# A change to a kernel

A Trainium2 kernel in raw Bass. Each change is traced through the code before it is run; then its result is given, and at the end why.

## The inputs

From the reference program:

~~~python
D_MODEL = 1024
BATCH = 1
SEQ = 256
DEPTH = 1
MIX_WIDTH = D_MODEL
N_MLSTM_HEADS = 4
MLSTM_HEAD_DIM = 128
MLSTM_WIDTH = N_MLSTM_HEADS * MLSTM_HEAD_DIM
N_SB_HEADS = 8
SB_HEAD_DIM = 64
SB_WIDTH = N_SB_HEADS * SB_HEAD_DIM
CONV_WIDTH = 4
MLSTM_CHUNK = 128
SB_BLOCK = 128
PROJ_WIDTH = 4 * MLSTM_WIDTH + 2 * N_MLSTM_HEADS + 3 * SB_WIDTH
PROJ_SPLITS = (2 * MLSTM_WIDTH, 3 * MLSTM_WIDTH, 4 * MLSTM_WIDTH,
               4 * MLSTM_WIDTH + N_MLSTM_HEADS, 4 * MLSTM_WIDTH + 2 * N_MLSTM_HEADS)
MEM_TOKENS = 256
N_XATTN_HEADS = 4
XATTN_HEAD_DIM = D_MODEL // N_XATTN_HEADS
PEER_HEADS = 8
PEER_N_KEYS = 128
PEER_N_EXPERTS = PEER_N_KEYS * PEER_N_KEYS
PEER_TOPK = 16
PEER_QUERY_DIM = 256
PEER_HALF = PEER_QUERY_DIM // 2
PEER_CHUNK = 128
EPS = 1e-6
DEPTH_2 = 2
N_META = 16
D_CONV = 512
CONV_A_WIDTH = 3
DN_HEADS = 4
DN_HEAD_DIM = 128
DN_DIM = DN_HEADS * DN_HEAD_DIM
DN_CONV_WIDTH = 4
DN_CHUNK = 64
D_MIX = D_CONV + DN_DIM
SWA_HEADS = 16
SWA_KV_HEADS = 4
def setup_inputs(seed=0):
    out = dict(first_inputs(seed))
    for name, value in second_inputs(seed + 1).items():
        if name != "x":
            out[name + "_2"] = value
    return out
def setup_inputs(seed=0):
    import zlib
    import numpy as np
    out = dict(_drawn_inputs(seed))
    spreads = {}
    factors = {'conv_b': 2.932,
     'igate_b': 64.0,
     'mlstm_norm_g': 3.519,
     'sb_norm_g': 3.438,
     'xattn_norm_g': 8.0,
     'mem_norm_g': 8.0,
     'ffn_norm_g': 7.608,
     'dn_norm_w_2': 3.315,
     'swa_q_norm_w_2': 8.0,
     'swa_k_norm_w_2': 8.0,
     'swa_sinks_2': 8.0}
    for name, (base, spread) in spreads.items():
        noise = np.random.default_rng([zlib.crc32(name.encode()), seed]).standard_normal(out[name].shape)
        drawn = base * np.exp(spread * noise) if base else spread * noise
        out[name] = __import__('jax').numpy.asarray(drawn.astype(out[name].dtype))
    for name, factor in factors.items():
        out[name] = (out[name] * factor).astype(out[name].dtype)
    return out
~~~

## The kernel

This version passes the check below. Parts that the changes do not touch are left out, as marked.

~~~python
from contextlib import ExitStack
import numpy as np
import concourse.bass as bass
from concourse import mybir
F32 = mybir.dt.float32
F32R = mybir.dt.float32r
U32 = mybir.dt.uint32
ALU = mybir.AluOpType
ACT = mybir.ActivationFunctionType
AX = mybir.AxisListType
P = 128
T1 = 256
T2 = 272
# ... lines 14 to 32 left out
    at, out = 0, {}
# ... lines 34 to 66 left out
        self.sems, self.marks, self.ends, self.e, self.sem, self.final = sems, {}, {}, None, None, False
# ... lines 68 to 71 left out
    def up(self, *key):
        assert self.marks.get(key, (self.sem,))[0] is self.sem
        self.n += 1
        self.marks[key] = (self.sem, self.n)
        self.ends[self.name] = (self.sem, self.n)
        return self.sem, 1
    def at(self, *key):
        return self.marks[key] if self.final else self.marks.get(key, (self.sem, 0))
    def now(self):
        return self.sem, self.n
    def end(self, name):
        return self.ends.get(name, (self.sem, 0)) if self.final else (self.sem, 0)
    def wait_ge(self, sem, value):
        if value and self.passed.get(sem.name, 0) < value:
            self.passed[sem.name] = value
            self.e.wait_ge(sem, value)
# ... lines 88 to 204 left out
def build(nc, d):
    top = ExitStack()
    with top:
        def sbuf(ctx, name, shape, dt=F32):
            return ctx.enter_context(nc.sbuf_tensor(name, shape, dt))
        def sem(name):
            return top.enter_context(nc.semaphore(name))
        T = Lane({s: sem(f"tensor_{s}") for s in STAGES})
        V = Lane({s: sem(f"vector_{s}") for s in STAGES})
        A = Lane({s: sem(f"scalar_{s}") for s in STAGES})
        G = Lane({s: sem(f"gpsimd_{s}") for s in STAGES})
# ... lines 216 to 228 left out
        B = [top.enter_context(nc.psum_tensor(f"bank{i}", [P, 512], F32)) for i in range(8)]
# ... lines 230 to 232 left out
        with ExitStack() as ph:
            gains = [sbuf(ph, f"row{q}", [P, NC, T1]) for q in range(2)]
# ... lines 235 to 246 left out
        with ExitStack() as ph:
            vtok = sbuf(ph, "vtok", [P, 2, 512])
            og = sbuf(ph, "og", [P, 4, T1])
            qs = sbuf(ph, "qs", [P, 4, T1])
            ks = sbuf(ph, "ks", [P, 4, T1])
# ... lines 252 to 258 stand in the diff
        with ExitStack() as ph:
            qT = sbuf(ph, "qT", [P, 8, T1])
            O = [[sbuf(ph, f"o0{q}", [P, NC, P], F32R) for q in range(2)]]
# ... lines 262 to 266 left out
        with ExitStack() as ph:
# ... lines 268 to 272 left out
            with ExitStack() as two:
                O.append([sbuf(two, f"o1{q}", [P, NC, P], F32R) for q in range(2)])
# ... lines 275 to 302 left out
        with ExitStack() as ph:
            ain = sbuf(ph, "ain", [P, 2, 2 + T2])
            cva = sbuf(ph, "cva", [P, 2, T2])
            qkv = sbuf(ph, "qkv", [P, 12, T2])
# ... lines 307 to 318 stand in the diff
                                   for name, dims, sq in (("AT", [4], True), ("QKD", [4], True),
                                                          ("Qm", [2, 4], True), ("XX", [2, 4], True),
# ... lines 321 to 346 left out
        s_con = sem("con_loaded")
# ... lines 348 to 353 left out
        def C(name, lo=0, hi=None):
            at, n = CCOL[name]
            return con[:, at + lo:at + (n if hi is None else hi)]
# ... lines 357 to 359 left out
        ident = C("ident")
        eps = C("eps")
        SINK = vec[:, VCOL["sinks"][0]:VCOL["sinks"][0] + 16]
# ... lines 363 to 368 stand in the diff
                                 stop=(stop and k == len(pairs) - 1), skip_group_check=True)
            return ins
        def tr(out, in_, n):
            return T.e.transpose(out, in_, ident[0:n, 0:n])
        def copyA(out, in_):
            return A.e.activation(out, in_, ACT.Copy, bias=0.0, scale=1.0)
        def act(out, in_, func, bias=0.0, scale=1.0, accum=None):
            if accum is None:
                return A.e.activation(out, in_, func, bias=bias, scale=scale)
            return A.e.activation(out, in_, func, bias=bias, scale=scale, accum_out=accum)
        def stt(out, a, s, b, op0, op1):
            return V.e.scalar_tensor_tensor(out=out, in0=a, scalar=s, in1=b, op0=op0, op1=op1)
        def ts(out, a, s1, op0, s2=None, op1=None):
            if op1 is None:
                return V.e.tensor_scalar(out, a, s1, None, op0)
            return V.e.tensor_scalar(out, a, s1, s2, op0, op1)
# ... lines 385 to 416 left out
        def split_vector(n):
            w = slab(n)
            V.wait_ge(*A.at("whi", n))
            V.e.tensor_tensor(low(n), w, high(n).bitcast(F32), ALU.subtract).then_inc(*V.up("wlo", n))
# ... lines 421 to 424 left out
        def split_half_vector(i):
            hs = slice(1024 * i, 1024 * i + 1024)
            V.wait_ge(*A.at("whi", 0, i))
            V.e.tensor_tensor(low(0)[:, hs], slab(0)[:, hs], high(0)[:, hs].bitcast(F32), ALU.subtract).then_inc(*V.up("wlo", 0, i))
# ... lines 429 to 487 left out
        def proj_tok(name, i, j, lhs, block, last, ready):
# ... lines 489 to 498 left out
            if last:
                T.marks["slab", n] = T.now()
        def gain_scalar(key, src, g, width, hi, c):
            act(hi[:, c, 0:width], src[:, c, 0:width], ACT.Copy, scale=vcol(g, c)).then_inc(*A.up(key, "hi", c))
        def square_scalar(key, src, width, c, sq=sqT):
            act(sq[:, c, 0:width], src[:, c, 0:width], ACT.Square).then_inc(*A.up(key, "sq", c))
        def root_scalar(key, width, bank, rs=rsb):
            A.wait_ge(*T.at(key, "sum"))
            act(rs[:, 0:width], bank[:, 0:width], ACT.Sqrt, bias=eps).then_inc(*A.up(key, "root"))
        def gain_vector(key, src, g, width, split, c):
            hi, lo = split
            V.wait_ge(*A.at(key, "hi", c))
            stt(lo[:, c, 0:width], src[:, c, 0:width], vcol(g, c), hi[:, c, 0:width].bitcast(F32),
                ALU.mult, ALU.subtract).then_inc(*V.up(key, "lo", c))
        def norm_of_vector(key, width, rs=rsb):
            V.wait_ge(*A.at(key, "root"))
            V.e.reciprocal(rs[:, 0:width], rs[:, 0:width]).then_inc(*V.up(key, "rs"))
# ... lines 516 to 520 left out
        def squares_gpsimd(key, width, sq=sqT):
# ... lines 522 to 527 left out
        def sum_tensor(key, width, bank, sq=sqT):
            T.wait_ge(*G.at(key, "acc"))
            mm(bank[:, 0:width], [(C("o1024"), sq[:, 0, 0:width])]).then_inc(*T.up(key, "sum"))
        def columns_tensor(key, blocks, bank, rs=rsb):
            T.wait_ge(*V.at(key, "rs"))
            for n, (s, ln) in enumerate(blocks):
                ins = mm(bank[0:ln, 300 + n:301 + n], [(rs[0:1, s:s + ln], C("ones")[0:1, 0:1])])
            ins.then_inc(*T.up(key, "col"))
        def scaled_vector(to, bank, key, width, rs=rsb, np_=P):
            V.wait_ge(*V.at(key, "rs"))
            return V.e.tensor_tensor(to, bank, rs[0:np_, 0:width], ALU.mult)
        def gate_pair(g, c):
            return g[:, :, :, :].rearrange("p a c h -> p (a c h)")[:, 4 * c:4 * c + 36]
        def by_gate(x):
            return x.unsqueeze(1).unsqueeze(3).to_broadcast([P, 2, 8, 4])
# ... lines 543 to 549 stand in the diff
        def lstm_bufs(h):
            ea, ex = (t384[2 * h], t384[2 * h + 1]) if h < 3 else after_conv
# ... lines 552 to 555 left out
        def mix1_sync():
# ... lines 557 to 565 left out
            S.e.dma_start(con[:, HEAD:NCON], d["con"][:, HEAD:NCON]).then_inc(s_con, 16)
            S.e.dma_start(gates2[:, :, :, :], d["gates2"][:, :, :, :]).then_inc(s_con, 16)
# ... lines 568 to 570 left out
        def mix1_tensor():
# ... lines 572 to 601 left out
            T.wait_ge(*V.at("mrow"))
            T.wait_ge(s_con, 32)
# ... lines 604 to 625 left out
        def mlstm_tensor(h, s):
            ea, ex, b0, b1 = lstm_bufs(h)
            if s == 0:
# ... lines 629 to 631 left out
                    T.wait_ge(*V.at("ev", "w_in", 1, 1))
                if h == 2:
# ... lines 634 to 640 stand in the diff
                if h == 0:
                    T.wait_ge(*V.at("ccol"))
# ... lines 643 to 646 left out
            elif s == 7:
# ... lines 648 to 652 left out
                mm(None, [(vtok[:, 0, hc], ea[:, 0:T1], b0[:, 0:T1]), (vtok[:, 1, hc], ea[:, T1:384], b0[:, P:T1])])
                mm(None, [(C("ones"), ea[:, 0:T1], b0[:, T1:512]), (C("ones"), ea[:, T1:384], b0[:, T1 + P:512])]).then_inc(*T.up("lN", h))
            elif s == 14:
                T.wait_ge(*A.at("lsq", h))
                mm(b1[:, 0:T1], [(C("o128"), ea[:, 0:T1])]).then_inc(*T.up("lR", h))
        def mlstm_vector(h, s):
            ea, ex, b0, b1 = lstm_bufs(h)
            e0 = ex[:, 0:T1]
            if s == 2:
                V.wait_ge(*T.at("mb", h))
                V.wait_ge(*V.at("ccol"))
                V.wait_ge(*A.at("qk", 7))
                stt(ea[:, 0:T1], b0[:, 0:T1], ccol[:, 0, h:h + 1], NMI[:, 0:T1], ALU.add, ALU.add).then_inc(*V.up("t0", h))
            elif s == 3:
                stt(ea[:, T1:384], b0[:, P:T1], ccol[:, 1, h:h + 1], NMI[:, T1:384], ALU.add, ALU.add).then_inc(*V.up("t1", h))
# ... lines 668 to 671 left out
            elif s == 8:
                V.wait_ge(*T.at("lN", h))
                V.wait_ge(*A.at("tx", h))
                V.e.tensor_tensor(e0, b0[:, T1:512], e0, ALU.max).then_inc(*V.up("m0", h))
            elif s == 9:
                V.wait_ge(*V.at("m0", h))
                stt(e0, b0[:, T1:512], -1.0, e0, ALU.mult, ALU.max).then_inc(*V.up("m1", h))
            elif s == 10:
                V.wait_ge(*V.at("m1", h))
                V.e.reciprocal(e0, e0).then_inc(*V.up("m2", h))
# ... lines 682 to 685 left out
            elif s == 12:
                V.wait_ge(*V.at("m3", h))
                V.e.tensor_tensor(e0, b0[:, 0:T1], e0, ALU.mult).then_inc(*V.up("num", h))
            elif s == 16:
                V.wait_ge(*A.at("lroot", h))
                V.e.reciprocal(ea[:, 0:T1], ea[:, 0:T1]).then_inc(*V.up("rroot", h))
                V.wait_ge(*V.now())
                stt(mixed[:, h, :], e0, vcol("ml_g", h), ea[:, 0:T1], ALU.mult, ALU.mult).then_inc(*V.up("mix", h))
        def mlstm_scalar(h, s):
            ea, ex, b0, b1 = lstm_bufs(h)
# ... lines 696 to 698 left out
            elif s == 5:
                A.wait_ge(*V.at("t1", h))
                act(ex[:, 0:T1], b0[:, T1:2 * T1], ACT.Exp).then_inc(*A.up("tx", h))
# ... lines 702 to 704 left out
            elif s == 15:
                A.wait_ge(*T.at("lR", h))
                act(ea[:, 0:T1], b1[:, 0:T1], ACT.Sqrt, bias=eps).then_inc(*A.up("lroot", h))
        def stick_tensor(h, s):
            a, z, b, p, lo, hi = stick_bufs(h)
            if s == 0:
# ... lines 711 to 723 left out
                mm(b[:, T1:384], [(ks[lo:hi, p, P:T1], qs[lo:hi, p, P:T1])]).then_inc(*T.up("sS", h))
            elif s == 6:
                T.wait_ge(*V.at("sp", h))
                mm(None, [(C("ltri"), a[:, 0:T1], b[:, 0:T1]), (C("ones"), a[:, T1:384], b[:, P:T1])])
                mm(b[:, T1:384], [(C("ltri"), a[:, T1:384])]).then_inc(*T.up("sC", h))
# ... lines 729 to 734 left out
            elif s == 13 and h % 2:
                T.wait_ge(*A.at("ssq", h))
                mm(b[:, 0:T1], [(C("bd64"), z[:, 0:T1])]).then_inc(*T.up("sR", h))
        def stick_vector(h, s):
            a, z, b, p, lo, hi = stick_bufs(h)
# ... lines 740 to 756 left out
            elif s == 7:
                V.wait_ge(*T.at("sC", h))
                V.e.tensor_tensor(a[:, :], z[:, :], b[:, 0:384], ALU.subtract).then_inc(*V.up("sz", h))
            elif s == 15 and h % 2:
                V.wait_ge(*A.at("sroot", h))
                V.wait_ge(*T.at("lS", p))
                V.e.reciprocal(z[:, 0:T1], z[:, 0:T1]).then_inc(*V.up("sroot", h))
                V.wait_ge(*V.now())
                stt(mixed[:, 4 + p, :], qs[:, p, :], vcol("sb_g", p), z[:, 0:T1], ALU.mult, ALU.mult).then_inc(*V.up("mix", 4 + p))
        def stick_scalar(h, s):
            a, z, b, p, lo, hi = stick_bufs(h)
            if s == 3:
                A.wait_ge(*V.at("za", h))
                act(a[:, :], a[:, :], ACT.Exp, scale=-1.0).then_inc(*A.up("se", h))
            elif s == 4:
                A.wait_ge(*A.at("se", h))
                act(a[:, :], a[:, :], ACT.Ln, bias=1.0).then_inc(*A.up("sln", h))
# ... lines 774 to 776 left out
            elif s == 10:
                A.wait_ge(*T.at("sO", h))
                copyA(qs[lo:hi, p, :], b[lo:hi, 0:T1]).then_inc(*A.up("so", h))
# ... lines 780 to 784 left out
            elif s == 14 and h % 2:
                A.wait_ge(*T.at("sR", h))
                act(z[:, 0:T1], b[:, 0:T1], ACT.Sqrt, bias=eps).then_inc(*A.up("sroot", h))
# ... lines 788 to 805 left out
        def tap1_scalar(c):
# ... lines 807 to 811 left out
            act(cacc[:, k, :], pre[:, k, 3:3 + T1], ACT.Copy, scale=vcol("conv_w", 4 * c + 3)).then_inc(*A.up("tap1", c))
        def silu1_scalar(c):
            A.wait_ge(*V.at("cv", c, 2))
            act(qk[:, c, :], cacc[:, c % 2, :], ACT.Silu, bias=vcol("conv_b", c)).then_inc(*A.up("qk", c))
# ... lines 816 to 821 left out
        def values1_scalar(i):
            A.wait_ge(*V.at("n1", "col"))
            for j in range(2):
                A.wait_ge(*T.at("pj", "w_in", i, j))
                act(vtok[:, j, (i - 4) * 256:(i - 4) * 256 + 256], pbank("w_in", i, j)[:, 0:256], ACT.Copy,
                    scale=rcol[:, j:j + 1]).then_inc(*A.up("ev", "w_in", i, j))
# ... lines 828 to 834 left out
        def mix1_vector():
# ... lines 836 to 859 left out
            V.e.tensor_tensor(tmp, b[32:36, 0:T1], rsb[32:36, 0:T1], ALU.mult).then_inc(*V.up("gate_raw", 1))
            V.wait_ge(*V.now())
            ts(li, li, vcol("ib", 0, 4), ALU.add).then_inc(*V.up("gate_rows", 0))
            ts(tmp, tmp, vcol("fb", 0, 4), ALU.add).then_inc(*V.up("gate_rows", 1))
            V.wait_ge(*V.now())
            stt(MR, tmp, -1.0, tmp, ALU.mult, ALU.max).then_inc(*V.up("fabs"))
# ... lines 866 to 877 left out
            ts(lf, tmp, -1.0, ALU.mult, s2=0.0, op1=ALU.max).then_inc(*V.up("fneg"))
            V.wait_ge(*V.now())
            V.e.tensor_tensor(lf, lf, MR, ALU.add).then_inc(*V.up("lf"))
            V.wait_ge(*V.now())
            V.wait_ge(s_con, 32)
            V.e.tensor_tensor_scan(Bc, one1, lf, 0.0, ALU.mult, ALU.subtract).then_inc(*V.up("Bc"))
            V.wait_ge(*V.now())
            V.e.tensor_tensor(cc, li, Bc, ALU.subtract).then_inc(*V.up("cc"))
            V.wait_ge(*V.at("cc"))
# ... lines 887 to 895 stand in the diff
            V.e.tensor_copy(ccol[:, :, :].rearrange("p a b -> p (a b)"), B[3][:, 0:8]).then_inc(*V.up("ccol"))
            for x in MIX:
# ... lines 898 to 918 left out
                if name == "w_in" and i < 12:
                    V.wait_ge(*T.at("pj", name, i, j))
                    to = (qs if i < 10 else ks)[:, 2 * (i % 2) + j, :]
                    scaled_vector(to, pbank(name, i, j)[:, 0:T1], "n1", T1).then_inc(*V.up("ev", name, i, j))
# ... lines 923 to 925 left out
        def mix1_scalar():
# ... lines 927 to 950 left out
            act(MR, MR, ACT.Exp, scale=-1.0).then_inc(*A.up("fexp"))
            A.wait_ge(*A.now())
            act(MR, MR, ACT.Ln, bias=1.0).then_inc(*A.up("fln"))
# ... lines 954 to 966 left out
            for x in MIX:
# ... lines 968 to 990 left out
                if name == "w_in" and i > 11:
                    A.wait_ge(*T.at("pj", name, i, j))
                    act(vs[:, j, (i - 12) * 256:(i - 12) * 256 + 256], pbank(name, i, j)[:, 0:256], ACT.Copy,
                        scale=rcol[:, j:j + 1]).then_inc(*A.up("ev", name, i, j))
                elif name == "wkv" and i > 3:
                    A.wait_ge(*V.at("nm", "col"))
                    A.wait_ge(*T.at("pj", name, i, j))
                    act(vtm[:, j, (i - 4) * 256:(i - 4) * 256 + 256], pbank(name, i, j)[:, 0:256], ACT.Copy,
# ... lines 999 to 1006 stand in the diff
        UWAS = {(0, 1): ("xl", 0, 0), (1, 1): ("xl", 1, 0), (2, 1): ("ev", "wq", 3, 0), (3, 1): ("ev", "wq", 3, 1)}
# ... lines 1008 to 1031 left out
        def unit_vector(h, n, s):
# ... lines 1033 to 1037 left out
            elif s == 2:
                V.wait_ge(*V.at("xm", h, n))
                ts(q[:, 1:2], q[:, 0:1], -1.0 / 16.0, ALU.mult).then_inc(*V.up("xn", h, n))
            elif s == 4:
                V.wait_ge(*A.at("xe", h, n))
                V.e.reciprocal(q[:, 3:4], q[:, 2:3]).then_inc(*V.up("xr", h, n))
            elif s == 5:
                V.wait_ge(*V.at("xr", h, n))
                e = eb[h + 4 * n]
                ts(e[:, :], e[:, :], q[:, 3:4], ALU.mult).then_inc(*V.up("xp", h, n))
# ... lines 1048 to 1050 left out
            elif s == 10:
                V.wait_ge(*A.at("xh", h, n))
                hi, lo = O[n]
                cs = slice(2 * h, 2 * h + 2)
                V.e.tensor_tensor(lo[:, cs, :], b[:, 0:T1].rearrange("p (a t) -> p a t", a=2), hi[:, cs, :].bitcast(F32),
                                  ALU.subtract).then_inc(*V.up("xl", h, n))
        def unit_scalar(h, n, s):
            b = B[UBANK[h, n]]
            if s == 3:
                q = xst[:, 2 * h + n, :]
                A.wait_ge(*V.at("xn", h, n))
                act(eb[h + 4 * n][:, :], b[:, 0:T1], ACT.Exp, bias=q[:, 1:2], scale=1.0 / 16.0, accum=q[:, 2:3]).then_inc(*A.up("xe", h, n))
# ... lines 1063 to 1067 left out
        def xat_tensor_item(x):
# ... lines 1069 to 1073 left out
            elif what == "nxs":
                T.wait_ge(*G.at("nx", "acc"))
                mm(B[2][:, 0:T1], [(C("o1024"), sqT[:, 0, 0:T1])]).then_inc(*T.up("nx", "sum"))
# ... lines 1077 to 1134 left out
        def xat_vector_item(x):
            what = x[0]
            if what == "mixp":
                c = x[1]
                V.wait_ge(*A.at("mixhi", c))
                V.e.tensor_tensor(MM[1][:, c, :], mixed[:, c, :], MM[0][:, c, :].bitcast(F32), ALU.subtract).then_inc(*V.up("mixlo", c))
# ... lines 1141 to 1155 left out
            elif what == "xg":
# ... lines 1157 to 1164 left out
                to = htok[:, n, half * 512:half * 512 + 512]
# ... lines 1166 to 1471 left out
        def peer_scalar_item(x):
            if x[0] == "parts":
                ahead(N_PQ + x[1], split_scalar)
            elif x[0] == "scp":
                h = x[1]
                A.wait_ge(*T.at("sc", h))
                for n in range(2):
                    act(sc[:, n, 2 * h:2 * h + 2, :].rearrange("p a b -> p (a b)"), B[2 + h % 2][:, n * 256:n * 256 + 256],
                        ACT.Copy, scale=rcol[:, n:n + 1]).then_inc(*A.up("sc", n, h))
# ... lines 1481 to 1489 left out
            elif x[0] == "v":
# ... lines 1491 to 1495 left out
                act(a_, a_, ACT.Gelu, scale=rcol[:, n:n + 1]).then_inc(*A.up("gelu", q))
                A.wait_ge(*A.at("gelu", q))
                A.wait_ge(*V.at("gat", n, e_ // 16))
                act(a_, a_, ACT.Copy, scale=gat[:, n, e_ // 16, e_ % 16:e_ % 16 + 1]).then_inc(*A.up("act", q))
# ... lines 1500 to 1502 left out
                act(dg[q % NDG][:, :], ident, ACT.Copy, scale=acts[:, n, e_:e_ + 1]).then_inc(*A.up("diag", q))
# ... lines 1504 to 1604 left out
        def fin_vector():
            V.stage("fin")
            for c in range(NC):
                V.wait_ge(*A.at("an0", "hi", c))
                stt(HH[1][:, c, 144:T2], XR[:, c, P:T1], gfa[:, c:c + 1], HH[0][:, c, 144:T2].bitcast(F32),
                    ALU.mult, ALU.subtract).then_inc(*V.up("an0", "lo", c))
# ... lines 1611 to 1613 left out
        def fin_scalar():
            A.stage("fin")
            for half in range(2):
                A.wait_ge(*V.at("peer_x", 1, half))
                for c in range(4 * half, 4 * half + 4):
                    act(HH[0][:, c, 144:T2], XR[:, c, P:T1], ACT.Copy, scale=gfa[:, c:c + 1]).then_inc(*A.up("an0", "hi", c))
# ... lines 1620 to 1625 left out
            act(rsb[:, 16:T2], B[3][:, 16:T2], ACT.Sqrt, bias=gfa[:, 8:9]).then_inc(*A.up("an0", "root_x"))
            act(rsb[:, 0:16], B[3][:, 0:16], ACT.Sqrt, bias=eps).then_inc(*A.up("an0", "root"))
            act(rsf, B[2][:, 16:T2], ACT.Sqrt, bias=eps).then_inc(*A.up("nf", "root"))
# ... lines 1629 to 1631 left out
        NL = [[i for i, q in enumerate(LEVELS) if q < ln] for _, ln in CHUNKS]
        CSTEPS = [9 + 4 * (len(x) - 1) for x in NL]
# ... lines 1634 to 1639 stand in the diff
        CBANK = [(B[6], B[7]), (B[2], B[3]), (B[4], B[5])]
        RBANK = [(None, B[3], B[4], B[5]), (B[6], B[7], B[2], B[3]), (B[4], B[5], None, B[6])]
# ... lines 1642 to 1653 left out
        def an_sums_tensor():
            T.wait_ge(*A.at("an0", "sq", 1))
            mm(B[2][:, 144:T2], [(C("o1024"), SQL[:, c, :]) for c in range(NC)])
            mm(B[3][:, 144:T2], [(gf2(c), SQL[:, c, :]) for c in range(NC)]).then_inc(*T.up("an0", "sum"))
        def mix2_tensor():
# ... lines 1659 to 1670 left out
            for x in MIX2:
# ... lines 1672 to 1677 left out
                elif x[0] == "dcols":
                    T.wait_ge(*V.at("decay", 2))
                    T.wait_ge(*A.at("nf", "root"))
                    for ci, (s, ln) in enumerate(CHUNKS):
                        ins = mm(B[3][0:ln, 4 * ci:4 * ci + 4], [(bd[:, s:s + ln], ident[0:4, 0:4])])
# ... lines 1683 to 1692 left out
        def out2_tensor(i, j):
# ... lines 1694 to 1702 left out
            if j == 3:
                T.marks["slab", n] = T.now()
# ... lines 1705 to 1712 left out
        def part2_vector(c):
            V.wait_ge(*A.at("m2hi", c))
            V.e.tensor_tensor(HH[1][:, c, :], sqT[:, c, :], HH[0][:, c, :].bitcast(F32), ALU.subtract).then_inc(*V.up("m2lo", c))
        def delta_tensor(what, h, s):
            if what == "unit":
                q, sq = h, (bbt, kbe)[h]
                bs, bb = B[2 + 3 * q], (B[3 + 3 * q], B[4 + 3 * q])
                if s == 1:
                    T.wait_ge(*A.at("nf", "root"))
                    T.wait_ge(*A.at("usq", q, 3))
                    mm(bs[0:4, 0:T2], [(C("selc", 4 * k, 4 * k + 4), sq[:, k, :]) for k in range(4)]).then_inc(*T.up("usum", q))
                elif 4 <= s <= 7:
                    k = s - 4
                    if k == 0:
                        T.wait_ge(*V.at("urs", q))
                        T.wait_ge(*V.at("dcols", 2))
                        T.wait_ge(*V.at("dtb"))
# ... lines 1730 to 1763 stand in the diff
                    x = qkv[:, base + k, :]
                    stt(x, x, float(128 ** -0.5) if q == 0 else 1.0, B[3 + 3 * q + k % 2][:, 0:T2], ALU.mult, ALU.mult).then_inc(*V.up("unit", q, k))
            elif what == "be" and s == 1:
                b = B[(6, 7, 2, 3)[h]][:, 0:T2]
                V.wait_ge(*T.at("be", h))
                V.wait_ge(*V.at("unit", 1, h))
                V.e.tensor_tensor(kbt[:, h, :], qkv[:, 4 + h, :], b, ALU.mult).then_inc(*V.up("tk", h))
                V.wait_ge(*A.at("qkv", 8 + h))
                v_ = qkv[:, 8 + h, :]
# ... lines 1773 to 1779 stand in the diff
                o_ = kbt[:, k, :]
                stt(o_, o_, vcol("dn_g", 0), B[2 + k][:, 0:T2], ALU.mult, ALU.mult).then_inc(*V.up("on", k))
# ... lines 1782 to 1784 left out
        def delta_scalar(what, h, s):
            if what == "unit":
                q = h
                if s == 0 and q == 1:
                    unit_squares(1)
# ... lines 1790 to 1796 stand in the diff
                A.wait_ge(*T.at("usum", 0))
                copyA(bbt[:, h, :], b).then_inc(*A.up("tb", h))
                act(ebT[:, h, :], b, ACT.Exp).then_inc(*A.up("tx2", h))
            elif what == "out" and s == 0:
                A.wait_ge(*A.at("o", 2))
# ... lines 1802 to 1808 stand in the diff
            Q4, X4, Y4 = Qm[ci], XX[ci], Yb[ci]
            X, XT = X4[:, 0, :, :], X4[:, 1, :, :]
            def at(b, h):
                return b[0:ln, h * ln:h * ln + ln]
            if s == 1:
                T.wait_ge(*V.at("tv", 3))
                T.wait_ge(*A.at("tx2", 3))
                for h in range(4):
                    ins = mm(at(b0, h), [(qkv[:, 4 + h, w], kbt[:, h, w])])
# ... lines 1818 to 1822 left out
            elif s == 5:
                T.wait_ge(*V.at("XT", ci, 0))
                if ci:
                    for h in range(4):
                        for r in HALVES:
                            ins = mm(b0[r, 64 * h:64 * h + 64], [(XT[r, h, 0:64], ident[r, r])])
                else:
                    for h in range(4):
                        ins = tr(at(b0, h), XT[:, h, :], ln)
                ins.then_inc(*T.up("trX", ci))
            elif ci and 7 <= s < CSTEPS[ci] - 6:
# ... lines 1834 to 1841 left out
                elif k == 2:
                    T.wait_ge(*A.at("Y", ci, l))
                    for h in range(4):
                        for r in HALVES:
                            ins = mm(b0[r, 64 * h:64 * h + 64], [(Y4[r, h, 0:64], XT[r, h, 0:64])])
# ... lines 1847 to 1889 left out
        def chunk_vector(ci, s):
# ... lines 1891 to 1894 left out
            if s == 0:
                for h in range(4):
                    V.wait_ge(*A.at("tb", h))
                    stt(A4[:, h, :], bbt[0:ln, h, w], cols[0:ln, ci, 0, h:h + 1], NMI[0:ln, 0:ln], ALU.subtract, ALU.add).then_inc(*V.up("dm", ci, h))
            elif s == 1 and ci < 2:
                V.e.tensor_tensor(el[0:ln, ci, 0, :], bbt[0:ln, :, s0 + ln - 1], cols[0:ln, ci, 0, :], ALU.subtract).then_inc(*V.up("el", ci))
            elif s == 3:
# ... lines 1902 to 1904 left out
                if ci:
                    for i, r in enumerate(HALVES):
                        V.e.tensor_tensor(X[r, :, 64:P], heads(b0, ln)[r, :, r], A4[r, :, r], ALU.mult).then_inc(*V.up("td", ci, i))
                    up, lo = HALVES
                    V.wait_ge(*V.at("tqk", ci))
                    V.e.tensor_tensor(A4[up, :, lo], heads(b0, ln)[up, :, lo], A4[up, :, lo], ALU.mult).then_inc(*V.up("ta", ci))
                else:
                    V.wait_ge(*V.now())
                    V.e.tensor_tensor(A4[:, :, :], heads(b0, ln), A4[:, :, :], ALU.mult).then_inc(*V.up("ta", ci))
            elif s == 4 and ci:
# ... lines 1915 to 1917 left out
                V.e.tensor_tensor(XT[:, :, 0:64], wide(C("id64")), Q4[:, 0, :, 0:64], ALU.subtract).then_inc(*V.up("XT", ci, 0))
            elif s == 4:
# ... lines 1920 to 1922 left out
                V.e.tensor_tensor(XT, wide(ident[0:ln, 0:ln]), Q4[:, 0, :, :], ALU.subtract).then_inc(*V.up("XT", ci, 0))
            elif 7 <= s < CSTEPS[ci] - 2:
                l, k = 1 + (s - 7) // 4, (s - 7) % 4
                if k == 3 and ci and l == 6:
                    V.wait_ge(*T.at("YX", ci, 6))
                    ts(XT[HALVES[0], :, 64:P], packed(b0)[HALVES[0], :, :], -1.0, ALU.mult).then_inc(*V.up("XT", ci, 6))
                elif k == 3 and ci:
                    V.wait_ge(*T.at("XY", ci, l))
                    V.e.tensor_tensor(X[:, :, 0:64], X[:, :, 0:64], packed(b1), ALU.subtract).then_inc(*V.up("X", ci, l))
                    V.e.tensor_tensor(XT[:, :, 0:64], XT[:, :, 0:64], packed(b0), ALU.subtract).then_inc(*V.up("XT", ci, l))
                elif k == 3:
                    V.wait_ge(*T.at("YX", ci, l))
                    if l + 1 in NL[ci]:
                        V.wait_ge(*T.at("XY", ci, l))
                        V.e.tensor_tensor(X, X, heads(b1, ln), ALU.subtract).then_inc(*V.up("X", ci, l))
                    V.e.tensor_tensor(XT, XT, heads(b0, ln), ALU.subtract).then_inc(*V.up("XT", ci, l))
# ... lines 1939 to 1945 left out
        def chunk_scalar(ci, s):
# ... lines 1947 to 1953 left out
            elif s == 6:
                A.wait_ge(*T.at("trX", ci))
                if ci:
                    copyA(XX[ci][:, 0, :, 0:64], packed(b0)).then_inc(*A.up("X", ci))
                else:
                    copyA(XX[ci][:, 0, :, :], heads(b0, ln)).then_inc(*A.up("X", ci))
# ... lines 1960 to 2077 left out
        def tap2_scalar(i, j):
# ... lines 2079 to 2083 left out
            act(cacc2[:, k, :], pre2[:, k, 3:3 + T2], ACT.Copy, scale=vcol("dn_conv", 4 * c + 3)).then_inc(*A.up("tap2", c))
# ... lines 2085 to 2087 left out
        def side2_vector(i, j):
# ... lines 2089 to 2100 left out
            else:
# ... lines 2102 to 2108 left out
                elif part == 1:
# ... lines 2110 to 2112 left out
                    ts(cva[:, k, :], ain[:, k, 2:2 + T2], vcol("conv_a", 3 * c + 2), ALU.mult).then_inc(*V.up("ca0", c))
# ... lines 2114 to 2141 left out
        def mix2_vector():
# ... lines 2143 to 2155 left out
            V.wait_ge(*G.at("rows_zero"))
            scaled_vector(be, B[6][0:4, 0:T2], "an0", T2, np_=4).then_inc(*V.up("be_raw"))
            V.e.tensor_tensor(tmp2, B[6][32:36, 0:T2], rsb[32:36, 0:T2], ALU.mult).then_inc(*V.up("dt_raw"))
            V.wait_ge(*V.now())
            ts(tmp2, tmp2, vcol("dtb", 0, 4), ALU.add).then_inc(*V.up("dtb"))
            V.wait_ge(*V.now())
            stt(gg, tmp2, -1.0, tmp2, ALU.mult, ALU.max).then_inc(*V.up("dabs"))
# ... lines 2163 to 2215 left out
        def decay_vector():
            V.wait_ge(*A.at("dln"))
            stt(sp_, tmp2, 0.0, gg, ALU.max, ALU.add).then_inc(*V.up("dsp"))
            V.wait_ge(*V.now())
            V.wait_ge(*A.at("alog"))
            ts(gg, sp_, ea4, ALU.mult, s2=-1.0, op1=ALU.mult).then_inc(*V.up("gg"))
# ... lines 2222 to 2227 stand in the diff
                V.e.reciprocal(rsf, rsf).then_inc(*V.up("nf", "rs"))
                V.wait_ge(*V.now())
# ... lines 2230 to 2235 left out
        def mix2_scalar():
# ... lines 2237 to 2241 left out
            act(be, be, ACT.Sigmoid).then_inc(*A.up("beta"))
            A.wait_ge(*V.at("dabs"))
            act(gg, gg, ACT.Exp, scale=-1.0).then_inc(*A.up("dexp"))
            act(ea4, vcol("alog", 0, 4), ACT.Exp).then_inc(*A.up("alog"))
            A.wait_ge(*A.at("dexp"))
            act(gg, gg, ACT.Ln, bias=1.0).then_inc(*A.up("dln"))
# ... lines 2248 to 2284 left out
            square_scalar("fn0", xT, T2, c)
        def mix2_gpsimd():
# ... lines 2287 to 2294 stand in the diff
                    G.wait_ge(*A.at("tx2", 3))
                    G.wait_ge(*T.at("usum", 1))
# ... lines 2297 to 2343 left out
        def ffn_vector(l):
# ... lines 2345 to 2358 left out
            def low(c):
                V.wait_ge(*A.at("ahi", l, c))
                V.e.tensor_tensor(actT[1][:, c, 0:nt], ga[:, c % 3, 0:nt], actT[0][:, c, 0:nt].bitcast(F32), ALU.subtract).then_inc(*V.up("alo", l, c))
# ... lines 2362 to 2397 left out
        def ffn_scalar(l):
# ... lines 2399 to 2408 left out
            for c in range(22):
# ... lines 2410 to 2420 left out
                act(ga[:, s, 0:nt], gp[:, s, 2 + at - lo:2 + T2 - lo], ACT.Copy, scale=vcol(f"fc{l}", 3 * c + 2)).then_inc(*A.up("gin", l, c))
# ... lines 2422 to 2447 left out
        def ob(it):
# ... lines 2449 to 2451 left out
        def k_sum_tensor(c):
# ... lines 2453 to 2455 left out
            mm(B[2][0:4, 0:T2], [(C("selq", 16 * c, 16 * c + 4), tw[c][:, :])], c == 0, c == 1).then_inc(*T.up("rsum2", "k", c))
# ... lines 2457 to 2733 left out
        def swa_vector():
# ... lines 2735 to 2738 left out
            for x in SWA:
# ... lines 2740 to 2757 left out
                elif x[0] == "kn" and x[1] == "rcp":
                    V.wait_ge(*A.at("rroot2", "k"))
                    V.e.reciprocal(nk_[0:4, :], nk_[0:4, :]).then_inc(*V.up("rrow", "k"))
# ... lines 2761 to 2781 left out
        def swa_scalar():
            A.stage("swa")
            A.wait_ge(*T.at("pj", "dn0", 15))
            for x in SWA:
# ... lines 2786 to 2791 left out
                if x[0] == "pj" and x[1] == "sv":
# ... lines 2793 to 2796 left out
                    act(vt2[0:ln, n, :], pbank("sv", i, n)[0:ln, 0:256], ACT.Copy,
                        scale=rcol[0:ln, n:n + 1]).then_inc(*A.up("ev", "sv", i, n))
# ... lines 2799 to 2802 left out
                elif x[0] == "kn" and x[1] == "root":
                    A.wait_ge(*T.at("rsum2", "k", 1))
                    A.wait_ge(*G.at("nk_zero"))
                    act(nk_[0:4, :], B[2][0:4, 0:T2], ACT.Sqrt, bias=eps[0:4, :], scale=1.0 / 64).then_inc(*A.up("rroot2", "k"))
# ... lines 2807 to 2888 left out
def constants():
    c = np.zeros((P, NCON), np.float32)
    def put(name, a):
        at, n = CCOL[name]
        c[0:a.shape[0], at:at + n] = a
    i = np.arange(P)
    put("ident", np.eye(P))
    put("o1024", np.full((P, P), 1.0 / 1024))
    put("o128", np.full((P, P), 1.0 / 128))
    put("bd64", (i[:, None] // 64 == i[None, :] // 64) / 64.0)
    put("ltri", (i[:, None] >= i[None, :]) * 1.0)
    put("ones", np.ones((P, P)))
    z = np.zeros((P, P))
    inc = np.where(i[:, None] <= i[None, :], 0.0, NEG)
    stc = np.where(i[:, None] < i[None, :], 0.0, NEG)
# ... lines 2904 to 2913 stand in the diff
    put("id64", (j == k) * 1.0)
    m16 = np.zeros((P, 16))
    cur = np.where(i[None, :] <= i[:, None], 0.0, NEG)
    prev = np.where(i[None, :] > i[:, None], 0.0, NEG)
    put("mb1", np.concatenate([m16, prev, cur], 1))
    put("mb0", np.concatenate([m16, cur], 1))
    put("mbm", cur[0:16, 0:16])
    put("one272", np.ones((P, 272)))
    put("eps", np.full((P, 1), EPS))
    put("selc", np.broadcast_to(np.eye(4).reshape(1, 16), (P, 16)))
    sq = np.zeros((P, 8, 16))
    for q in range(8):
        sq[0:64, q, 2 * q] = sq[64:P, q, 2 * q + 1] = 1.0
    put("selq", sq.reshape(P, 128))
    return c
def pack(w, n, kc, f):
    return np.ascontiguousarray(w.reshape(kc, P, n, f).transpose(2, 1, 0, 3).reshape(n, P, kc * f))
def cols_of(a):
    a = a.reshape(a.shape[0] // P, P, -1)
    return a.transpose(1, 0, 2).reshape(P, -1)
def kernel(**inputs):
# ... lines 2935 to 2939 left out
    vec = np.zeros((P, NVEC), np.float32)
    def put(name, x):
        at, n = VCOL[name]
        vec[0:x.shape[0], at:at + n] = x
    for name, src in (("mix_g", "mix_norm_g"), ("xat_g", "xattn_norm_g"), ("mem_g", "mem_norm_g"), ("ffn_g", "ffn_norm_g"),
                      ("conv_b", "conv_b"), ("ml_g", "mlstm_norm_g"), ("sb_g", "sb_norm_g"), ("dn_g", "dn_norm_w_2")):
        put(name, cols_of(a[src][0]))
    put("fin_g", cols_of(a["final_norm_g"]))
    put("conv_w", cols_of(a["conv_w"][0].T))
    for l in range(2):
        put(f"an{l}", cols_of(a["attn_norm_w_2"][l]))
        put(f"fn{l}", cols_of(a["ffn_norm_w_2"][l]))
        put(f"fc{l}", cols_of(a["ffn_conv_w_2"][l].T))
    put("conv_a", cols_of(a["conv_a_w_2"][0].T))
    put("dn_conv", cols_of(a["dn_conv_w_2"][0].T))
    put("sq_g", cols_of(np.concatenate([a["swa_q_norm_w_2"][0]] * 2)))
# ... lines 2956 to 3002 left out
~~~

## The check

Each version is built for the chip and then run in the instruction-level simulator with its race detector on. The run must end, and the outputs must be finite and agree with the reference within bounds. A version can fail by a data race, a semaphore race, a deadlock, NaN or inf, wrong values, a read of memory that it has not written, or a refusal by the build. The simulator fills memory that was never written with NaN and refuses most reads of bytes that still belong to an earlier tile. The race detector takes semaphore waits and drains, with what follows from them, as order. Queue order serves between TensorE's matmuls and transposes, except in the row-tile case below; on another engine it does not order a compute instruction's write after an earlier compute instruction's read, whatever the distance. It also counts as data races, when nothing orders them, two engines on one PSUM bank and 32-partition quadrant, reads included; two matmuls from different row tiles of one tiling mode into one bank and quadrant; and two Pool instructions in which different Q7 cores both read or both write the same 16 partitions, the cores being counted from each operand's start partition. A wait on an engine's compute instruction covers its earlier compute instructions. Most reads of SBUF or PSUM bytes last written under another tensor's name are refused, padding included.

## Change 1, to the kernel above

~~~diff
--- before.py
+++ after.py
@@ -252,7 +252,9 @@
             vs = sbuf(ph, "vs", [P, 2, 512])
             pre = sbuf(ph, "pre", [P, 2, 3 + T1])
             cacc = sbuf(ph, "cacc", [P, 2, T1])
-            rows = sbuf(ph, "rows", [P, 8, T1])
+            rows = sbuf(ph, "rows", [P, 6, T1])
+            mrow = sbuf(ph, "mrow", [P, 2, T1], F32R)
+            sel1 = sbuf(ph, "sel1", [P, 512], F32R)
             ccol = sbuf(ph, "ccol", [P, 2, 4])
             t384 = [sbuf(ph, f"t384_{i}", [P, 384]) for i in range(8)]
         mixed = qk
@@ -307,12 +309,14 @@
             pre2 = sbuf(ph, "pre2", [P, 2, 3 + T2])
             cacc2 = sbuf(ph, "cacc2", [P, 2, T2])
             rows2 = sbuf(ph, "rows2", [P, 5, T2])
+            rows3 = sbuf(ph, "rows3", [P, 2, T2], F32R)
+            sel2 = sbuf(ph, "sel2", [P, 512], F32R)
             cols = sbuf(ph, "cols", [P, 3, 5, 4])
             bbt = sbuf(ph, "bbt", [P, 4, T2])
             ebT = sbuf(ph, "ebT", [P, 4, T2])
             kbt = sbuf(ph, "kbt", [P, 4, T2])
             kbe = sbuf(ph, "kbe", [P, 4, T2])
-            nrm = sbuf(ph, "nrm", [P, 2, T2])
+            nrm = sbuf(ph, "nrm", [P, 2, T2], F32R)
             el = sbuf(ph, "el", [P, 3, 2, 4])
             AT, QKD, Qm, XX, Yb = ([sbuf(ph, f"{name}{ci}", [ln] + dims + [ln if sq else P])
                                     for ci, (_, ln) in enumerate(CHUNKS)]
@@ -363,6 +367,12 @@
         NMI, NMS = C("nmi"), C("nms")
         def bsel(h):
             return C("sel", h * P, h * P + P)
+        def bselr(selr, h):
+            return selr[:, h * P:h * P + P]
+        def two_terms(key, to, row):
+            V.e.tensor_copy(to[0:4], row).then_inc(*V.up(key, "hi"))
+            V.wait_ge(*V.now())
+            V.e.tensor_tensor(to[32:36], row, to[0:4].bitcast(F32), ALU.subtract).then_inc(*V.up(key, "two"))
         def mm(out, pairs, start=True, stop=True):
             for k, pr in enumerate(pairs):
                 ins = T.e.matmul(pr[2] if len(pr) > 2 else out, pr[0], pr[1], start=(start and k == 0),
@@ -543,7 +553,7 @@
         MIX = order_of(MIX_ORDER)
         TB = [(0, 128), (128, 128)]
         li, lf, Bc, cc, tmp, MR = (rows[0:4, i, :] for i in range(6))
-        mrow = rows[:, 6:8, :]
+        mrow2 = mrow
         one1 = C("one272")[0:4, 0:T1]
         rsm = memT[:, 0, :]
         after_conv = [x[:, :, :].rearrange("p a t -> p (a t)")[:, 0:384] for x in (cacc, pre)]
@@ -634,7 +644,8 @@
                     T.wait_ge(*A.at("ev", "w_in", 4, 1))
                 if h == 3:
                     T.wait_ge(*V.at("num", 0))
-                mm(b0[:, :], [(bsel(h), mrow.rearrange("p a t -> p (a t)"))]).then_inc(*T.up("mb", h))
+                T.wait_ge(*G.at("selr"))
+                mm(b0[:, :], [(bselr(sel1, h), mrow2[:, :, :].rearrange("p a t -> p (a t)"))]).then_inc(*T.up("mb", h))
             elif s == 1:
                 T.wait_ge(*A.at("qk", h))
                 T.wait_ge(*A.at("qk", 4 + h))
@@ -887,9 +898,13 @@
             V.e.tensor_tensor_scan(tmp, one1, cc, 0.0, ALU.mult, ALU.max).then_inc(*V.up("cmax"))
             V.wait_ge(*V.now())
             V.wait_ge(*G.at("mrow_zero"))
-            ts(rows[0:4, 6, :], tmp, -1.0, ALU.mult).then_inc(*V.up("mrow0"))
+            ts(lf, tmp, -1.0, ALU.mult).then_inc(*V.up("mrow0"))
             V.wait_ge(*V.now())
-            V.e.tensor_tensor(rows[0:4, 7, :], rows[0:4, 6, :], Bc, ALU.subtract).then_inc(*V.up("mrow"))
+            V.e.tensor_tensor(MR, lf, Bc, ALU.subtract).then_inc(*V.up("mrow1"))
+            two_terms("mrow0", mrow2[:, 0, :], lf)
+            V.wait_ge(*V.at("mrow1"))
+            two_terms("mrow1", mrow2[:, 1, :], MR)
+            V.marks["mrow",] = V.now()
             ahead(PLACE["w_in", 6], split_vector)
             outs1_vector(7)
             V.wait_ge(*T.at("ccol"))
@@ -999,8 +1014,10 @@
                         scale=rcol[:, 2 + j:3 + j]).then_inc(*A.up("ev", name, i, j))
         def mix1_gpsimd():
             G.stage("mix1")
-            G.e.memset(mrow, 0.0).then_inc(*G.up("mrow_zero"))
+            G.e.memset(mrow[:, :, :].bitcast(F32), 0.0).then_inc(*G.up("mrow_zero"))
             squares_gpsimd("n1", T1)
+            G.wait_ge(s_con, 32)
+            G.e.tensor_copy(sel1[:, :], C("sel")).then_inc(*G.up("selr"))
             squares_gpsimd("nm", T1)
         XAT = order_of(XAT_ORDER)
         UBANK = {(0, 0): 2, (1, 0): 3, (2, 0): 6, (3, 0): 7, (0, 1): 2, (1, 1): 3, (2, 1): 0, (3, 1): 1}
@@ -1634,6 +1651,9 @@
         MIX2 = order_of(MIX2_ORDER)
         be, gg, bd, tmp2, sp_ = (rows2[0:4, i, :] for i in range(5))
         nrm4 = nrm[0:4, :, :]
+        nrm2 = nrm
+        root4 = (gg, tmp2)
+        beta2, decay2 = (rows3[:, i, :] for i in range(2))
         ea4 = cols[0:4, 0, 4, 0:1]
         LV = C("lvl").rearrange("p (l i) -> p l i", l=6)
         HALVES = (slice(0, 64), slice(64, P))
@@ -1730,34 +1750,41 @@
                         T.wait_ge(*A.at("beta"))
                     if k > 1:
                         T.wait_ge(*V.at("unit", q, k - 2))
-                    mm(bb[k % 2][:, 0:T2], [(bsel(k), nrm[:, q, :])]).then_inc(*T.up("ub", q, k))
+                    mm(bb[k % 2][:, 0:T2], [(bselr(sel2, k), nrm2[:, q, :])]).then_inc(*T.up("ub", q, k))
             elif what == "bd" and s == 0:
                 if h in (1, 2):
                     T.wait_ge(*V.at("unit", 0, h + 1))
                 else:
                     T.wait_ge(*A.at("uroot", h // 3))
-                T.wait_ge(*V.at("decay", 2))
-                mm(B[2 + h][:, 0:T2], [(bsel(h), rows2[:, 2, :])]).then_inc(*T.up("bd", h))
+                T.wait_ge(*V.at("decay2", "two"))
+                mm(B[2 + h][:, 0:T2], [(bselr(sel2, h), decay2)]).then_inc(*T.up("bd", h))
             elif what == "be" and s == 0:
                 if h < 2:
                     T.wait_ge(*V.at("unit", 1, h + 2))
                 else:
                     T.wait_ge(*A.at("tx2", h - 2))
-                T.wait_ge(*A.at("beta"))
-                mm(B[(6, 7, 2, 3)[h]][:, 0:T2], [(bsel(h), rows2[:, 0, :])]).then_inc(*T.up("be", h))
+                T.wait_ge(*V.at("beta2", "two"))
+                mm(B[(6, 7, 2, 3)[h]][:, 0:T2], [(bselr(sel2, h), beta2)]).then_inc(*T.up("be", h))
             elif what == "out" and s == 1:
                 T.wait_ge(*A.at("osq"))
                 mm(B[7][0:4, 0:T2], [(C("selc", 4 * k, 4 * k + 4), kbe[:, k, :]) for k in range(4)]).then_inc(*T.up("osum"))
             elif what == "out" and 4 <= s <= 7:
                 k = s - 4
                 T.wait_ge(*V.at("ors"))
-                mm(B[2 + k][:, 0:T2], [(bsel(k), nrm[:, 0, :])]).then_inc(*T.up("ob", k))
+                mm(B[2 + k][:, 0:T2], [(bselr(sel2, k), nrm2[:, 0, :])]).then_inc(*T.up("ob", k))
+        def root_two(q, *key):
+            V.e.reciprocal(sp_, root4[q]).then_inc(*V.up("rcp", *key))
+            V.wait_ge(*V.now())
+            V.e.tensor_copy(nrm2[0:4, q, :], sp_).then_inc(*V.up("rhi", *key))
+            V.wait_ge(*V.now())
+            V.e.tensor_tensor(nrm2[32:36, q, :], sp_, nrm2[0:4, q, :].bitcast(F32), ALU.subtract).then_inc(*V.up("rlo", *key))
         def delta_vector(what, h, s):
             if what == "unit":
                 q, base = h, (0, 4)[h]
                 if s == 3:
                     V.wait_ge(*A.at("uroot", q))
-                    V.e.reciprocal(nrm4[:, q, :], nrm4[:, q, :]).then_inc(*V.up("urs", q))
+                    root_two(q, "u", q)
+                    V.marks["urs", q] = V.now()
                 elif s > 4:
                     k = s - 5
                     V.wait_ge(*T.at("ub", q, k))
@@ -1773,7 +1800,8 @@
                 V.e.tensor_tensor(v_, v_, b, ALU.mult).then_inc(*V.up("tv", h))
             elif what == "out" and s == 3:
                 V.wait_ge(*A.at("oroot"))
-                V.e.reciprocal(nrm4[:, 0, :], nrm4[:, 0, :]).then_inc(*V.up("ors"))
+                root_two(0, "o")
+                V.marks["ors",] = V.now()
             elif what == "out" and s > 4:
                 k = s - 5
                 V.wait_ge(*T.at("ob", k))
@@ -1790,7 +1818,8 @@
                 elif s == 2:
                     A.wait_ge(*T.at("usum", q))
                     A.wait_ge(*G.at("nrm_zero"))
-                    act(nrm4[:, q, :], B[2 + 3 * q][0:4, 0:T2], ACT.Sqrt, bias=eps[0:4, :]).then_inc(*A.up("uroot", q))
+                    A.wait_ge(*V.at("decay", 2))
+                act(root4[q], B[2 + 3 * q][0:4, 0:T2], ACT.Sqrt, bias=eps[0:4, :]).then_inc(*A.up("uroot", q))
             elif what == "bd" and s == 1:
                 b = B[2 + h][:, 0:T2]
                 A.wait_ge(*T.at("bd", h))
@@ -1802,7 +1831,7 @@
                 act(kbe[:, :, :], kbt[:, :, :], ACT.Square).then_inc(*A.up("osq"))
             elif what == "out" and s == 2:
                 A.wait_ge(*T.at("osum"))
-                act(nrm4[:, 0, :], B[7][0:4, 0:T2], ACT.Sqrt, bias=eps[0:4, :], scale=1.0 / 128).then_inc(*A.up("oroot"))
+                act(root4[0], B[7][0:4, 0:T2], ACT.Sqrt, bias=eps[0:4, :], scale=1.0 / 128).then_inc(*A.up("oroot"))
         def chunk_tensor(ci, s):
             (s0, ln), (b0, b1) = CHUNKS[ci], CBANK[ci]
             w = slice(s0, s0 + ln)
@@ -2222,6 +2251,10 @@
             V.wait_ge(*V.now())
             for ci, (s, ln) in enumerate(CHUNKS):
                 V.e.tensor_tensor_scan(bd[:, s:s + ln], C("one272")[0:4, 0:ln], gg[:, s:s + ln], 0.0, ALU.mult, ALU.add).then_inc(*V.up("decay", ci))
+            V.wait_ge(*A.at("beta"))
+            two_terms("beta2", beta2, be)
+            V.wait_ge(*V.at("decay", 2))
+            two_terms("decay2", decay2, bd)
         def final_norm_vector(c):
             if c == 0:
                 V.wait_ge(*A.at("nf", "root"))
@@ -2287,8 +2320,9 @@
             G.stage("mix2")
             G.wait_ge(*T.at("an0", "sum"))
             G.wait_ge(*V.at("gates2_f"))
-            G.e.memset(rows2[:, :, :], 0.0).then_inc(*G.up("rows_zero"))
-            G.e.memset(nrm[:, :, :], 0.0).then_inc(*G.up("nrm_zero"))
+            G.e.tensor_copy(sel2[:, :], C("sel")).then_inc(*G.up("sel2"))
+            G.e.memset(rows3[:, :, :].bitcast(F32), 0.0).then_inc(*G.up("rows_zero"))
+            G.e.memset(nrm[:, :, :].bitcast(F32), 0.0).then_inc(*G.up("nrm_zero"))
             for x in MIX2:
                 if x[0] == "kbe":
                     G.wait_ge(*V.at("tk", 3))
@@ -2904,10 +2938,10 @@
     put("nmi", np.concatenate([inc, z, inc], 1))
     put("nms", np.concatenate([stc, z, stc], 1))
     put("iota", np.broadcast_to(np.arange(16.0), (P, 16)))
-    sel = np.zeros((4, 4, P))
+    sel = np.zeros((36, 4, P))
     for h in range(4):
-        sel[h, h, :] = 1.0
-    put("sel", sel.reshape(4, 512))
+        sel[h, h, :] = sel[32 + h, h, :] = 1.0
+    put("sel", sel.reshape(36, 512))
     k, j = i[:, None] % 64, i[None, 0:64]
     lv = [((j // (2 * q) == k // (2 * q)) & (j // q % 2 == 1) & (k // q % 2 == 0)) * 1.0 for q in LEVELS[0:6]]
     put("lvl", np.concatenate(lv, 1))
~~~

### Trace

1. Hunks in order.
   - `rows` shrinks to 6 slots. `mrow` [P,2,256] and `sel1` [P,512] arrive as F32R.
   - `rows3` [P,2,272] and `sel2` [P,512] arrive as F32R, and `nrm` becomes F32R.
   - Helpers `bselr` and `two_terms` are added.
   - `mrow2` names `mrow`. The stage-1 broadcast matmul uses `sel1` and waits for G `selr`.
   - The `mrow0`/`mrow` chain goes through `lf` and `MR`, then `two_terms`.
   - GpSimd zeroes `mrow` by bitcast and copies `sel1` after `s_con` 32.
   - `nrm2`, `root4 = (gg, tmp2)`, `beta2` and `decay2` are named.
   - `delta_tensor` broadcasts use `sel2`, and those of `bd` and `be` wait on `two` marks. `root_two` is new.
   - The `unit` and `out` reciprocals go through `root_two`.
   - `delta_scalar` gains a `decay` wait, and the Sqrt writes `root4[q]` at a new indentation.
   - The `out` Sqrt writes `root4[0]`.
   - `decay_vector` ends with two `two_terms` calls.
   - The stage-2 GpSimd prologue copies `sel2` and zeroes `rows3` and `nrm`.
   - The `sel` constant has 36 rows.

2. Is the two-term arithmetic right? `two_terms` puts the rounded row in partitions 0–3 and the remainder in 32–35. `sel[h,h,:] = sel[32+h,h,:] = 1.0` adds both terms for head h. Partitions 4–31 and 36–127 are zero by memset and by the constant's zeros. The sum is high plus low, close to fp32.

3. Is the first-mixer chain ordered? `ts(lf, tmp, -1.0...)` follows a `V.wait_ge(*V.now())`, and the scan that read `lf` as input finished before an earlier such wait. `MR` is written next. `two_terms("mrow0", ...)` reads `lf` after the wait between the two instructions. The second call waits for `mrow1`. Its high copy is waited for before the remainder. `V.marks["mrow",] = V.now()` makes TensorE's `V.at("mrow")` the last increment, so both rows are complete. The memset is covered by `G.at("mrow_zero")`.

4. Who writes `sel1` before `bselr(sel1, h)`? GpSimd does, after `G.wait_ge(s_con, 32)`, and the matmul has `T.wait_ge(*G.at("selr"))`. That closes it.

5. Operands: the remainder write starts at partition 32, while its two SBUF inputs `row` and `to[0:4]` both start at partition 0. The cross-quadrant hang described for VectorE in the Trainium skill (VectorE page) needs two inputs in different quadrants, so it does not arise. Both matmul operands are F32R.

6. Who orders `sel2`? No wait names `sel2`. The copy precedes `rows_zero` and `nrm_zero` on GpSimd. ScalarE waits for `nrm_zero` before the s = 2 Sqrt, VectorE waits for `uroot`, and TensorE waits for `urs`. For `decay2` and `beta2`, VectorE has waited for `rows_zero`. A wait on a later instruction covers the copy.

7. `sp_` in `root_two`: for q = 1 the reciprocal overwrites what q = 0's remainder read. Between them VectorE waits for `T.at("ub", 0, k)`, whose matmul waited for `urs` 0, which is that remainder's increment. Ordered. The `nrm2` row 0 reuse in `out` likewise comes after the waits on `ub`.

8. Now the ScalarE Sqrt. Before, it stood inside `elif s == 2:` together with the waits on `usum` and `nrm_zero`. After, the branch holds only three waits, and `act(root4[q], B[2 + 3 * q][0:4, 0:T2], ACT.Sqrt, ...)` is indented at the level of `if s == 0 and q == 1:`. It therefore belongs to `if what == "unit":` and is issued for every s with which the function is called, not only s = 2.

9. Which s arrive? The test `if s == 0 and q == 1: unit_squares(1)` only has a purpose if the function is called at s = 0 for q = 1. The other engines' functions use s = 1, 3, 4–7 and 5–8 of the same items. The MIX2 list and the ScalarE dispatch are left out, so s = 0 with q = 1 is the firm case and the rest is probable.

10. Run q = 1, s = 0 by hand. ScalarE issues `unit_squares(1)`, giving `usq` 1, 0..3, then the extra Sqrt with no new wait. It reads bank 5, partitions 0–3, and writes `tmp2`. TensorE at q = 1, s = 1 has `bs = B[5]`, waits for `A.at("nf", "root")` and `A.at("usq", 1, 3)`, and writes `bs[0:4, 0:T2]`. Both waited increments belong to ScalarE instructions before the extra Sqrt: `nf` root is issued in `fin_scalar`, and `usq` stands just before. Does any wait place the matmul after that Sqrt? Neither printed wait does. ScalarE's `usum` wait comes only at s = 2, after the Sqrt in its queue. So a ScalarE read and a TensorE write of bank 5, quadrant 0 are unordered. The PSUM page of the Trainium skill treats this as a collision on bank × quadrant and asks for a semaphore between them.

11. If q = 0, s = 0 is also called, the Sqrt reads bank 2 and writes `gg` without the `decay` wait, while VectorE's `gg`, the `decay` scans and `usum` 0's write to bank 2 may be in progress. Its waits stand only in the s = 2 branch, so this is another race of the same form.

12. Do the repeated increments also cause a hang? `A.up("uroot", q)` overwrites the mark, and its assert only compares the semaphore. In the final pass `A.at("uroot", 0)` is the last repetition. With s up to 8, VectorE at s = 3 would wait for ScalarE's s = 8 item. If `bd` 0 step 1 or a projection drain stands before it on ScalarE, then `A.wait_ge(*T.at("bd", 0))` needs TensorE, which needs `uroot` 0, and the engines stop in a circle. The order is left out, so this is possible, likely if interleaved, and it comes later than the s = 0 and s = 1 steps.

13. Values: an extra Sqrt of old bank 5 contents could be NaN for negative numbers, but s = 2 rewrites `tmp2` before the reciprocal.

14. Weighing: the split arithmetic, `sel1`, `sel2` and the `sp_` reuse are closed. The de-indented Sqrt is met at s = 0, and its conflict with the `usum` matmul at s = 1 has no wait between. A stop through the overwritten `uroot` mark is second and depends on unseen order. The forecast is failure by a data race on PSUM bank 5 (and probably on bank 2 or `gg` first).

Verdict before the run: it fails with a data race (chance of passing: 4 in 100).

### Result

The version was refused by the build.

~~~text
AssertionError: Valid range for Sqrt on the Scalar Engine is [0.0, 3.32306998946229e35], got -11.636603
~~~

## Trying a fix

Step 8 found it: the de-indented `act(root4[q], ..., ACT.Sqrt, ...)` also runs outside s = 2. The -11.636603 is likely old bank data, the negative input of step 13. A repair must put the Sqrt back behind the `usum`, `nrm_zero` and `decay` waits.

~~~diff
--- before.py
+++ after.py
@@ -1820,5 +1820,5 @@
                     A.wait_ge(*G.at("nrm_zero"))
                     A.wait_ge(*V.at("decay", 2))
-                act(root4[q], B[2 + 3 * q][0:4, 0:T2], ACT.Sqrt, bias=eps[0:4, :]).then_inc(*A.up("uroot", q))
+                    act(root4[q], B[2 + 3 * q][0:4, 0:T2], ACT.Sqrt, bias=eps[0:4, :]).then_inc(*A.up("uroot", q))
             elif what == "bd" and s == 1:
                 b = B[2 + h][:, 0:T2]
~~~

Inside the s = 2 branch the Sqrt reads only sums of squares that `usum` has finished, so its input is never negative, and `uroot` is raised once per q. The `decay` wait orders the write of `gg` after the scans. The remaining risks are a circle through that new wait, since the item order is left out, the F32R space total, and the accuracy of the two-term rows. All look smaller than the fault removed. Chance of passing: 85 in 100.

The patched version failed with a data race.

~~~text
RaceCondition: Single-core race (core 0)
WRITE(rows2) without proper synchronization with prior op READ(rows2) which is DVE instruction #1455, but this WRITE is only synchronized with DVE instructions through #1454.
Prior Instruction I-2612 : DVE TensorTensor wait:S[vector_mix2]>=65 out=[dt.float32r@nrm_set+17408:[[544, 4], [1, 272]]] in=[dt.float32@rows2_set+1088:[[1360, 4], [1, 272]], dt.float32@nrm_set:[[544, 4], [1, 272]]] op=AluOpType.subtract  update:S[vector_mix2]++1
Current Instruction I-2614 : DVE Reciprocal wait:S[scalar_mix2]>=38 out=[dt.float32@rows2_set+1088:[[1360, 4], [1, 272]]] in=[dt.float32@rows2_set+816:[[1360, 4], [1, 272]]]  update:S[vector_mix2]++1
~~~

### A second try, on top of the first

The first fault is gone; one that it hid now shows. The new message names `rows2` at offset 1088, four rows of 272, which is `sp_`. The prior read is the q = 0 remainder of `root_two`, with `nrm` at offset 0, DVE instruction #1455. The current write is the q = 1 `reciprocal(sp_, root4[1])`, whose input at 816 is `tmp2`. It waits only for `uroot`, and the order known to it ends at #1454. So the `ub` 0 waits on which step 7 rests do not stand between the two, and VectorE's queue does not order a write after an earlier read. The repair has to wait for the latest vector increment before `sp_` is overwritten. At the head of `root_two` it serves q = 0, q = 1 and `out` alike.

~~~diff
--- before.py
+++ after.py
@@ -1774,4 +1774,5 @@
                 mm(B[2 + k][:, 0:T2], [(bselr(sel2, k), nrm2[:, 0, :])]).then_inc(*T.up("ob", k))
         def root_two(q, *key):
+            V.wait_ge(*V.now())
             V.e.reciprocal(sp_, root4[q]).then_inc(*V.up("rcp", *key))
             V.wait_ge(*V.now())
~~~

`V.now()` is the count after the last vector increment issued, so at q = 1 it includes the `rlo` of q = 0, and the write of `sp_` follows that read. The wait names only earlier work of the same engine and cannot close a circle. What may still show is a race in a buffer moved by the new F32R tensors, or an error bound exceeded by the two-term rows; both seem less likely than a pass. Chance of passing: 84 in 100.

The patched version passed the check.

The run confirms both hunks together; the patched version was not run on a chip. The patch cures the Sqrt fault for the check and orders the reuse of `sp_`. Its wait at the head of `root_two` also stands before q = 0 and `out`, where no run showed that it is needed, so it may order more there than it must. The second try said that the repair "has to wait for the latest vector increment"; that is too strong, since any wait that covers the `rlo` of q = 0 before the write of `sp_` would serve. Sharing `sp_` is kept.

## Why change 1 failed

The deciding rule is the Sqrt range, which the message gives. Before the change the Sqrt stood inside `elif s == 2:`, behind `usum`, so it read only finished sums of squares. The message names neither the item nor the bank, and the order of the items is left out, so which of the extra Sqrts met the negative value is not shown; that putting the line back removed the message is.

The second rule is the check's: outside TensorE, queue order does not put a compute instruction's write after an earlier compute instruction's read. Before, each `reciprocal` worked in place on its own `nrm4[:, q, :]`, so the two units shared no scratch row.

On a chip. The build refuses this version, so no program exists and nothing reaches a chip.

The trace in hindsight. Steps 8 and 9 reached the true cause. Step 13 saw the negative input but wrongly took it for harmless: it said the extra Sqrt "could be NaN for negative numbers, but s = 2 rewrites `tmp2` before the reciprocal". It assumed that only a consumed result matters, and never asked whether the instruction's own input is legal.

Step 14 then ranked the bank race first and forecast a data race, where the version was refused on the Sqrt range; it also counted the reuse of `sp_` as closed, which the second run refutes. The bank race, the one on `gg` in step 11 and the circle in step 12 are not shown by the runs. All three rest on the same misplaced line, and the patched version has none of them by that route, since it issues the Sqrt once per `q` behind its waits.

Step 7 was wrong about `sp_`. A wait on `T.at("ub", 0, k)` would have ordered the reuse, but only if it preceded step 3 of `q == 1` on VectorE. That rests on the order of `MIX2`, which is left out, and the second run showed the write without it. The patched version waits for `V.now()` instead.

To carry over. When an edit moves an activation out of the branch that holds its waits, list every step that now issues it and check what its input holds then against the function's domain. A Sqrt on leftover bank contents can be refused even if its output is later overwritten. When an edit makes two units share a scratch row on an engine other than TensorE, see that a wait covering the last read stands before the next write in the order in which the units are issued; where that order is not known, place a wait that does not depend on it.
